# A change to a kernel

A Trainium2 kernel in Tile. Each change is traced through the code before it is run; then its result is given, and at the end why.

## The inputs

From the reference program:

~~~python
D_MODEL = 1024
BATCH = 1
SEQ = 256
DEPTH = 2
N_HEADS = 8
HEAD_DIM = 128
N_KV_HEADS = 2
Q_PER_KV = N_HEADS // N_KV_HEADS
ATTN_WIDTH = N_HEADS * HEAD_DIM
KV_WIDTH = N_KV_HEADS * HEAD_DIM
IDX_HEADS = 8
IDX_DIM = 64
TOPK_MAX = 256
Q_BLOCK = 128
ROPE_THETA = 500000.0
ROPE_FRACTION = 4
SSD_EXPAND = 2
SSD_INNER = SSD_EXPAND * D_MODEL
SSD_HEAD_DIM = 64
SSD_HEADS = SSD_INNER // SSD_HEAD_DIM
SSD_GROUPS = 4
SSD_HEADS_PER_GROUP = SSD_HEADS // SSD_GROUPS
SSD_STATE = 128
SSD_CONV = 4
SSD_CHUNK = 128
SSD_CONV_DIM = SSD_INNER + 2 * SSD_GROUPS * SSD_STATE
FFN_DIM = 2816
FFN_CONV = 3
NORM_EPS = 1e-6
IN_SPLITS = (ATTN_WIDTH, KV_WIDTH, KV_WIDTH, IDX_HEADS * IDX_DIM, IDX_DIM, IDX_HEADS,
             SSD_INNER, SSD_CONV_DIM, SSD_HEADS, D_MODEL, D_MODEL)
IN_COLS = (ATTN_WIDTH + 2 * KV_WIDTH + IDX_HEADS * IDX_DIM + IDX_DIM + IDX_HEADS
           + SSD_INNER + SSD_CONV_DIM + SSD_HEADS + 2 * D_MODEL)
kernel_name = 'hybrid_dsa_ssd_convffn'
~~~

The reference program's inputs, by name, type and shape:

~~~text
x: float32 [1, 256, 1024]
norm_mix_w: float32 [2, 1024]
w_in: float32 [2, 1024, 9320]
ssd_conv_w: float32 [2, 4, 3072]
ssd_conv_b: float32 [2, 3072]
ssd_dt_bias: float32 [2, 32]
ssd_a_log: float32 [2, 32]
ssd_d: float32 [2, 32]
ssd_norm_w: float32 [2, 2048]
w_proj_attn: float32 [2, 1024, 1024]
w_proj_ssd: float32 [2, 2048, 1024]
w_out: float32 [2, 1024, 1024]
norm_ffn_w: float32 [2, 1024]
ffn_w_up: float32 [2, 1024, 5632]
ffn_conv_w: float32 [2, 3, 5632]
ffn_conv_b: float32 [2, 5632]
ffn_w_down: float32 [2, 2816, 1024]
norm_final_w: float32 [1024]
~~~

## The kernel

This version passes the check below.

~~~python
from contextlib import ExitStack
import numpy as np
import concourse.bass as bass
import concourse.tile as tile
from concourse import mybir
from concourse._compat import with_exitstack
F32 = mybir.dt.float32
F32R = mybir.dt.float32r
I32 = mybir.dt.int32
AF = mybir.ActivationFunctionType
OP = mybir.AluOpType
AX = mybir.AxisListType
PSUM = bass.MemoryType.PSUM
DRAM = bass.MemoryType.DRAM
P = 128
L = 2
T = 256
D = 1024
KD = D // P
NH = 8
NF = 22
XT = 24
EPS = 1e-6
SCALE = 128 ** -0.5
FILL = -3.0e38
TAKEN = -3.4e38
BIG = 1.0e30
TOPK = 64
RAW_BUFS = 5
SPLIT_BUFS = 3
_SMALL = {}
_n = 0
for _name, _w in (("nmw", L * KD), ("nfw", L * KD), ("nlw", KD), ("cw", L * 4 * XT), ("cb", L * XT),
                  ("dsk", L * 16), ("snw", L * 16), ("fw", L * 3 * 2 * NF), ("fb", L * 2 * NF),
                  ("dtb", L * 32), ("alog", L * 32)):
    _SMALL[_name] = (_n, _w)
    _n += _w
SMALL_W = _n
EARLY = {2: (12, "z0", "z1"), 3: (9, "z2", "z3"), 0: (6, "s0", "s1"), 1: (5, "s2", "s3"),
         4: (4, "x0", "x1"), 5: (3, "x2", "x3"), 6: (5, "ths", "ths"), 7: (12, "Xt", "pT")}
EARLY_MIX = {2: (20, "big0", "big0"), 3: (18, "big1", "big1"), 4: (16, "hxh", "hxh"), 5: (14, "hxl", "hxl"),
             6: (12, "ths", "ths"), 7: (10, "Xt", "pT")}
EARLY_FIRST = {}
ROPE_W = 16 * 2 + 16 * 2 + 8 * 2 + 8 * 2
@with_exitstack
def hybrid_kernel(ctx: ExitStack, tc: tile.TileContext, a: dict, out: bass.AP):
    nc = tc.nc
    const = ctx.enter_context(tc.tile_pool(name="const", bufs=1))
    wraw = ctx.enter_context(tc.tile_pool(name="wraw", bufs=RAW_BUFS))
    wsp = ctx.enter_context(tc.tile_pool(name="wsp", bufs=SPLIT_BUFS))
    act = ctx.enter_context(tc.tile_pool(name="act", bufs=1))
    tmp = ctx.enter_context(tc.tile_pool(name="tmp", bufs=2))
    psum = ctx.enter_context(tc.tile_pool(name="psum", bufs=2, space=PSUM))
    dram = ctx.enter_context(tc.tile_pool(name="dram", bufs=1, space=DRAM))
    def pst(tag, shape, bufs):
        t = psum.tile([P, 512], F32, name=tag, tag=tag, bufs=bufs)
        n = int(np.prod(shape[1:]))
        v = t[:shape[0], :n]
        if len(shape) == 3:
            v = v.rearrange("p (a b) -> p a b", a=shape[1])
        return v
    chunks, order, early = [], [], {}
    def add(src, b=8, c=128):
        order.append(len(chunks))
        chunks.append((src, b, c))
    def make_early(base, tiles):
        for e, (back, t0, t1) in tiles.items():
            early[base + e] = (t0, t1)
            if base:
                order.remove(base + e)
                order.insert(order.index(base - back) + 1, base + e)
    bases = []
    for l in range(L):
        bases.append(len(chunks))
        for c in range(2):
            for j in range(4):
                add(a["wi"][l, c, j], 2, 308)
        for c in range(3):
            for j in range(4):
                add(a["wq"][l, c, j], 2, 512)
        for i in range(8):
            add(a["wx"][l, i])
        for n in range(8):
            add(a["wx"][l, 8 + 2 * n])
            add(a["wx"][l, 9 + 2 * n])
            add(a["wgs"][l, n])
        for n in range(8):
            add(a["wga"][l, n])
            add(a["wpa"][l, n])
        for i in range(16):
            add(a["wz"][l, i])
        for j in range(8):
            add(a["wp1"][l, j])
        for n in range(4):
            add(a["wp2"][l, n, :, 0:8])
            add(a["wp2"][l, n, :, 8:16])
        for j in range(4):
            add(a["wo1"][l, j])
        for j in range(4):
            add(a["wo2"][l, j])
        for j in range(4):
            add(a["wu1"][l, j])
        for j in range(40):
            add(a["wu2"][l, j])
        for j in range(11):
            add(a["wd1"][l, j])
        for n in range(4):
            add(a["wd2"][l, n, :, 0:8])
            add(a["wd2"][l, n, :, 8:16])
            add(a["wd2"][l, n, :, 16:22], 6)
        make_early(len(chunks) - 12 - 11 - 44, EARLY)
    for base in bases:
        make_early(base, EARLY_MIX if base else {**EARLY_MIX, **EARLY_FIRST})
    st = {"cur": 0, "prep": 0, "dma": 0, "now": 0, "mm": None}
    lanes = {"norm": [], "attn": [], "scan": []}
    def side(lane, gen, delay):
        lanes[lane].append([st["now"] + delay, gen])
    def side_step(lane):
        q = lanes[lane]
        with tc.issue_after(st["mm"].ins):
            d = next(q[0][1], None)
        if d is None:
            q.pop(0)
        else:
            q[0][0] = st["now"] + d
    def side_steps():
        st["now"] += 1
        for lane, q in lanes.items():
            if q and q[0][0] <= st["now"]:
                side_step(lane)
    def finish(lane):
        while lanes[lane]:
            side_step(lane)
    raws, splits = {}, {}
    def load_some():
        while st["dma"] < len(order) and st["dma"] < st["prep"] + RAW_BUFS:
            i = order[st["dma"]]
            src, b, c = chunks[i]
            r = wraw.tile([P, 8 * 128], F32, name="raw", tag="raw")
            nc.sync.dma_start(r[:, :b * c].rearrange("p (b c) -> p b c", b=b), src)
            raws[i] = r[:, :b * c]
            st["dma"] += 1
    def split_tiles(j):
        if j in early:
            t0, t1 = early[j]
            if t0 == t1:
                t = act.tile([P, 2, 8 * 128], F32R, name=f"e{t0}", tag=t0)
                return [t[:, 0], t[:, 1]]
            return [(tmp if t in ("Xt", "pT") else act).tile([P, 8 * 128], F32R, name=f"e{t}", tag=t, bufs=1)
                    for t in (t0, t1)]
        return [wsp.tile([P, 8 * 128], F32R, name=t, tag=t) for t in ("whi", "wlo")]
    def take():
        i = st["cur"]
        with tc.high_priority():
            load_some()
            while st["prep"] < len(order):
                j = order[st["prep"]]
                if j not in early and sum(k not in early for k in splits) == SPLIT_BUFS:
                    break
                src, b, c = chunks[j]
                hi, lo = (t[:, :b * c] for t in split_tiles(j))
                r = raws.pop(j)
                nc.scalar.copy(out=hi, in_=r)
                nc.vector.tensor_sub(lo, r, hi.bitcast(F32))
                splits[j] = [t.rearrange("p (b c) -> p b c", b=b) for t in (hi, lo)]
                st["prep"] += 1
                load_some()
        st["cur"] += 1
        if st["mm"] is not None:
            side_steps()
        return splits.pop(i)
    ones = const.tile([P, P], F32, name="ones")
    nc.vector.memset(ones, 1.0)
    warm = const.tile([P, 1], F32, name="warm")
    nc.scalar.activation(warm, ones[:, 0:1], AF.Exp)
    small = const.tile([P, SMALL_W], F32, name="small")
    nc.scalar.dma_start(small[:, :L * KD], a["small"][:, :L * KD])
    xT = act.tile([P, KD, T], F32, name="xT")
    for k in range(0, KD, 2):
        nc.scalar.dma_start(xT[:, k:k + 2, :], a["x"][:, k:k + 2, :])
    nc.gpsimd.dma_start(small[:, L * KD:], a["small"][:, L * KD:])
    ident = const.tile([P, P], F32, name="ident")
    nc.gpsimd.dma_start(ident, a["ident"])
    tri = const.tile([P, P], F32, name="tri")
    nc.gpsimd.dma_start(tri, a["tri"])
    rope = const.tile([P, 2, ROPE_W], F32, name="rope")
    nc.gpsimd.dma_start(rope, a["rope"])
    cmask = const.tile([P, P], F32, name="cmask")
    nc.gpsimd.dma_start(cmask, a["cmask"])
    neg = const.tile([P, P], F32, name="neg")
    nc.vector.tensor_scalar(neg, cmask, -FILL, FILL, op0=OP.mult, op1=OP.add)
    def sm(name, l=None, n=None):
        o, w = _SMALL[name]
        v = small[:, o:o + w]
        if l is not None:
            v = v[:, l * (w // L):(l + 1) * (w // L)]
        return v
    half = const.tile([P, L * 5 * XT], F32, name="half")
    o0 = _SMALL["cw"][0]
    nc.vector.tensor_scalar(half, small[:, o0:o0 + L * 5 * XT], 0.5, None, op0=OP.mult)
    def cw(l, j, i):
        o = l * 4 * XT + j * XT + i
        return half[:, o:o + 1]
    def cb(l, i):
        o = L * 4 * XT + l * XT + i
        return half[:, o:o + 1]
    def fw(l, j, i):
        o = _SMALL["fw"][0] + l * 3 * 2 * NF + j * 2 * NF + i
        return small[:, o:o + 1]
    def fb(l, i):
        o = _SMALL["fb"][0] + l * 2 * NF + i
        return small[:, o:o + 1]
    def col(name, l, i):
        return sm(name, l)[:, i:i + 1]
    def rsqrt_col(src, n, scale, eps):
        m = tmp.tile([P, 8], F32, name="nm", tag="nm", bufs=2)[:, :n]
        y = tmp.tile([P, 8], F32, name="ny", tag="ny", bufs=3)[:, :n]
        t = tmp.tile([P, 8], F32, name="nt", tag="nt", bufs=2)[:, :n]
        nc.vector.tensor_scalar(m, src, scale, eps, op0=OP.mult, op1=OP.add)
        nc.vector.tensor_scalar(y.bitcast(I32), m.bitcast(I32), -0.5, float(0x5f3759df), op0=OP.mult, op1=OP.add)
        for _ in range(3):
            nc.vector.tensor_mul(t, y, y)
            nc.vector.scalar_tensor_tensor(t, t, -0.5, m, op0=OP.mult, op1=OP.mult)
            nc.vector.scalar_tensor_tensor(y, t, 1.5, y, op0=OP.add, op1=OP.mult)
        return y
    def diagonal(cols):
        dg = tmp.tile([P, 2, P], F32, name="dg", tag="dg", bufs=1)
        for c in range(2):
            nc.vector.tensor_scalar(dg[:, c, :], ident, cols[:, c:c + 1], None, op0=OP.mult)
        return dg
    def row_of(dg, ptag, pbufs, tag):
        ps = pst(ptag, [P, T], pbufs)
        nc.tensor.matmul(ps, ones, dg.rearrange("p a b -> p (a b)"), start=True, stop=True)
        r = tmp.tile([P, T], F32, name=tag, tag=tag, bufs=1)
        nc.scalar.copy(out=r, in_=ps)
        return r
    class Normed:
        def __init__(self, nw, split=True):
            self.nw = nw
            self.acc = tmp.tile([P, T], F32, name="ssq", tag="ssq", bufs=3)
            if split:
                self.h = [act.tile([P, 4, T], F32R, name=f"uh{i}", tag=t) for i, t in enumerate(("Bm", "Cm"))]
                self.l = [act.tile([P, 4, T], F32R, name=f"ul{i}", tag=t) for i, t in enumerate(("lg0", "lg1"))]
            self.split = split
        def hi(self, k):
            return self.h[k // 4][:, k % 4, :]
        def lo(self, k):
            return self.l[k // 4][:, k % 4, :]
        def ready(self, k):
            x = xT[:, k, :]
            if self.split:
                w = self.nw[:, k:k + 1]
                nc.scalar.activation(self.hi(k), x, AF.Copy, scale=w)
                nc.vector.scalar_tensor_tensor(self.lo(k), x, w, self.hi(k).bitcast(F32),
                                               op0=OP.mult, op1=OP.subtract)
            if k == 0:
                nc.scalar.activation(self.acc, x, AF.Square)
            else:
                sq = tmp.tile([P, T], F32, name="sq", tag="sq", bufs=2)
                nc.scalar.activation(sq, x, AF.Square)
                nc.gpsimd.tensor_add(self.acc, self.acc, sq)
        def scaled(self):
            h = act.tile([P, KD, T], F32R, name="hxh", tag="hxh")
            l = act.tile([P, KD, T], F32R, name="hxl", tag="hxl")
            for k in range(KD):
                t = tmp.tile([P, T], F32, name="ht", tag="ct", bufs=3)
                nc.vector.scalar_tensor_tensor(t, xT[:, k, :], self.nw[:, k:k + 1], self.row, op0=OP.mult, op1=OP.mult)
                nc.scalar.copy(out=h[:, k, :], in_=t)
                nc.vector.tensor_sub(l[:, k, :], t, h[:, k, :].bitcast(F32))
            return (lambda k: h[:, k, :]), (lambda k: l[:, k, :])
        def factor(self):
            ps = pst("sb", [P, 2], 2)
            for c in range(2):
                nc.tensor.matmul(ps[:, c:c + 1], self.acc[:, c * P:(c + 1) * P], ones[:, 0:1], start=True, stop=True)
            with tc.high_priority():
                self.cols = rsqrt_col(ps, 2, 1.0 / D, EPS)
                dg = diagonal(self.cols)
            yield 1
            self.row = row_of(dg, "sb", 2, "rrow")
    def acc_tile():
        return pst("acc", [P, T], 4)
    def feed(ps, w, hi, lo, ks, first, last):
        for j, k in enumerate(ks):
            f, e = first and j == 0, last and j == len(ks) - 1
            nc.tensor.matmul(ps, w[0][:, j, :], hi(k), start=f, stop=False)
            nc.tensor.matmul(ps, w[0][:, j, :], lo(k), start=False, stop=False)
            st["mm"] = nc.tensor.matmul(ps, w[1][:, j, :], hi(k), start=False, stop=e)
    def k_outer(n_pairs, hi, lo):
        pss = [acc_tile() for _ in range(4)]
        for j in range(n_pairs):
            wh, wl = take()
            wh = wh.rearrange("p (k n) c -> p k n c", k=2)
            wl = wl.rearrange("p (k n) c -> p k n c", k=2)
            for kk in range(2):
                for n in range(4):
                    feed(pss[n], (wh[:, kk, n:n + 1, :], wl[:, kk, n:n + 1, :]), hi, lo, [2 * j + kk],
                         j == 0 and kk == 0, j == n_pairs - 1 and kk == 1)
        return pss
    def n_outer(parts):
        ps = acc_tile()
        for i, (hi, lo, ks) in enumerate(parts):
            feed(ps, take(), hi, lo, ks, i == 0, i == len(parts) - 1)
        return ps
    nrm = Normed(sm("nmw", 0))
    for k in range(KD):
        nrm.ready(k)
    side("norm", nrm.factor(), 2)
    for l in range(L):
        tok = [act.tile([P, 8 * T], F32, name=f"big{t}", tag=f"big{t}")[:, :1856] for t in range(2)]
        V = [act.tile([P, T], F32, name=f"V{t}", tag=f"V{t}") for t in range(2)]
        wd = act.tile([P, 2, 40], F32, name="wd", tag="wd")
        def rotate(v, t, heads, dim, rot, o):
            h = rot // 2
            x = v.rearrange("p (h d) -> p h d", h=heads)
            cc = rope[:, t, o:o + rot][:, None, :].to_broadcast([P, heads, rot])
            sn = rope[:, t, o + rot:o + rot + h][:, None, :].to_broadcast([P, heads, h])
            sp = rope[:, t, o + rot + h:o + 2 * rot][:, None, :].to_broadcast([P, heads, h])
            r = tmp.tile([P, 160 * 2], F32, name="rot", tag="rot", bufs=2)[:, :heads * rot]
            r = r.rearrange("p (h d) -> p h d", h=heads)
            nc.vector.tensor_mul(r[:, :, 0:h], x[:, :, h:rot], sn)
            nc.vector.tensor_mul(r[:, :, h:rot], x[:, :, 0:h], sp)
            nc.vector.tensor_mul(x[:, :, 0:rot], x[:, :, 0:rot], cc)
            nc.vector.tensor_add(x[:, :, 0:rot], x[:, :, 0:rot], r)
        qiT = act.tile([P, 4, T], F32, name="qiT", tag="s0")
        kk4 = act.tile([P, 4, T], F32, name="kk4", tag="s1")
        kiT, kT = kk4[:, 0, :], kk4[:, 1:3, :]
        qT = [act.tile([P, 4, T], F32, name=f"qT{g}", tag=f"s{2 + g}") for g in range(2)]
        bias = [act.tile([P, (b + 1) * P], F32, name=f"bias{b}", tag=f"bias{b}") for b in range(2)]
        def index_stage():
            for t in range(2):
                s = slice(t * P, (t + 1) * P)
                rotate(tok[t][:, 0:576], t, 9, 64, 16, 64)
                kd = tmp.tile([P, 2, 64], F32, name="kd", tag="kd", bufs=1)
                nc.vector.tensor_copy(kd, tok[t][:, 512:576][:, None, :].to_broadcast([P, 2, 64]))
                yield 1
                ps = pst("sa", [P, 4, P], 2)
                for i in range(4):
                    nc.tensor.transpose(ps[:, i, :], tok[t][:, i * P:(i + 1) * P], ident)
                nc.scalar.copy(out=qiT[:, :, s], in_=ps)
                ps = pst("sa", [P, P], 2)
                nc.tensor.transpose(ps, kd.rearrange("p a b -> p (a b)"), ident)
                nc.scalar.copy(out=kiT[:, s], in_=ps)
            for b in range(2):
                yield 1
                yield from choose(b)
        def choose(b):
            qs = slice(b * P, (b + 1) * P)
            nk = (b + 1) * P
            dg = slice(b * P, nk)
            sc = tmp.tile([P, T], F32, name="sc", tag="sc", bufs=1)[:, :nk]
            for h in range(0, 8, 4):
                if h:
                    yield 1
                pss = [pst("sa", [P, 2, nk], 2) for _ in range(2)]
                for i in range(2):
                    for e in range(2):
                        hs = slice(e * 64, (e + 1) * 64)
                        nc.tensor.matmul(pss[e][:, i, :], qiT[hs, h // 2 + i, qs], kiT[hs, :nk], start=True, stop=True)
                for e in range(2):
                    rl = tmp.tile([P, 2 * T], F32, name="rl", tag="w2", bufs=2)[:, :2 * nk]
                    rl = rl.rearrange("p (a b) -> p a b", a=2)
                    nc.scalar.activation(rl, pss[e], AF.Relu)
                    for i in range(2):
                        hd = h + 2 * i + e
                        w = wd[:, b, hd:hd + 1]
                        if hd:
                            nc.vector.scalar_tensor_tensor(sc, rl[:, i, :], w, sc, op0=OP.mult, op1=OP.add)
                            continue
                        nc.vector.scalar_tensor_tensor(sc[:, dg], rl[:, i, dg], w, neg, op0=OP.mult, op1=OP.add)
                        if b:
                            nc.vector.tensor_scalar(sc[:, :P], rl[:, i, :P], w, None, op0=OP.mult)
            for i in range(TOPK // 8):
                m8 = tmp.tile([P, 8], F32, name="m8", tag="m8", bufs=2)
                nc.vector.max(out=m8, in_=sc)
                nc.vector.match_replace(out=sc, in_to_replace=m8, in_values=sc, imm_value=TAKEN)
            nc.vector.tensor_scalar(bias[b], sc, TAKEN, None, op0=OP.is_equal)
            nc.vector.tensor_mul(bias[b][:, dg], bias[b][:, dg], cmask)
            nc.vector.tensor_scalar(bias[b], bias[b], BIG, -BIG, op0=OP.mult, op1=OP.add)
        def heads_stage(o, n, dst):
            for t in range(2):
                rotate(tok[t][:, o:o + n * P], t, n, P, 32, 0)
            yield 1
            for t in range(2):
                ps = pst("sa", [P, n, P], 2)
                for i in range(n):
                    nc.tensor.transpose(ps[:, i, :], tok[t][:, o + i * P:o + (i + 1) * P], ident)
                nc.scalar.copy(out=dst[:, :, t * P:(t + 1) * P], in_=ps)
        dt = act.tile([P, 2, 32], F32, name="dt", tag="dt")
        dA = act.tile([P, 2, 32], F32, name="dA", tag="dA")
        Pc = act.tile([P, 2, 32], F32, name="Pc", tag="Pc")
        nP = act.tile([P, 2, 32], F32, name="nP", tag="nP")
        dec = act.tile([P, 32], F32, name="dec", tag="dec")
        prd = dram.tile([32, 2, P], F32, name=f"prd{l}")
        def decay_stage():
            def f64(tag):
                return tmp.tile([P, 2, 32], F32, name=tag, tag=tag, bufs=1)
            xd, u, z, z2, pl = f64("xd"), f64("u"), f64("z"), f64("z2"), f64("pl")
            ea = tmp.tile([P, 32], F32, name="ea", tag="ea", bufs=1)
            nc.scalar.activation(ea, sm("alog", l), AF.Exp)
            nc.vector.tensor_add(xd, wd[:, :, 8:40], sm("dtb", l)[:, None, :].to_broadcast([P, 2, 32]))
            nc.vector.scalar_tensor_tensor(u, xd, -1.0, xd, op0=OP.mult, op1=OP.min)
            nc.scalar.activation(u, u, AF.Exp)
            nc.vector.tensor_scalar(z, u, 2.0, None, op0=OP.add)
            nc.vector.reciprocal(z, z)
            nc.vector.tensor_mul(z, z, u)
            nc.vector.tensor_mul(z2, z, z)
            nc.vector.tensor_scalar(pl, z2, 2.0 / 17, None, op0=OP.mult)
            for n in range(15, 1, -2):
                nc.vector.scalar_tensor_tensor(pl, pl, 2.0 / n, z2, op0=OP.add, op1=OP.mult)
            nc.vector.scalar_tensor_tensor(pl, pl, 2.0, z, op0=OP.add, op1=OP.mult)
            nc.vector.scalar_tensor_tensor(dt, xd, 0.0, pl, op0=OP.max, op1=OP.add)
            nc.vector.tensor_mul(dA, dt, ea[:, None, :].to_broadcast([P, 2, 32]))
            yield 2
            ps = pst("sb", [P, 3, 32], 2)
            for c in range(2):
                nc.tensor.matmul(ps[:, c, :], tri, dA[:, c, :], start=True, stop=True)
            nc.tensor.matmul(ps[:, 2, :], ones, dA[:, 0, :], start=True, stop=True)
            nc.vector.tensor_copy(Pc, ps[:, 0:2, :])
            nc.vector.tensor_scalar(nP, Pc, -1.0, None, op0=OP.mult)
            nc.vector.tensor_sub(dec, Pc[:, 0, :], ps[:, 2, :])
            nc.scalar.activation(dec, dec, AF.Exp)
            ps = pst("sb", [32, 2, P], 2)
            for c in range(2):
                nc.tensor.matmul(ps[:, c, :], dA[:, c, :], tri, start=True, stop=True)
            pr = tmp.tile([32, 2, P], F32, name="pr", tag="rot", bufs=2)
            nc.scalar.copy(out=pr, in_=ps)
            nc.gpsimd.dma_start(prd, pr)
        for c in range(5):
            n = 308 if c < 2 else 512
            pss = [pst("acc", [P, n], 4) for _ in range(2)]
            for j in range(4):
                wh, wl = take()
                for kk in range(2):
                    k = 2 * j + kk
                    f, e = k == 0, k == KD - 1
                    for t in range(2):
                        s = slice(t * P, (t + 1) * P)
                        nc.tensor.matmul(pss[t], nrm.hi(k)[:, s], wh[:, kk, :], start=f, stop=False)
                        nc.tensor.matmul(pss[t], nrm.hi(k)[:, s], wl[:, kk, :], start=False, stop=False)
                        st["mm"] = nc.tensor.matmul(pss[t], nrm.lo(k)[:, s], wh[:, kk, :], start=False, stop=e)
            for t in range(2):
                r = nrm.cols[:, t:t + 1]
                if c == 0:
                    nc.scalar.activation(tok[t][:, 0:308], pss[t], AF.Copy, scale=r)
                elif c == 1:
                    nc.scalar.activation(tok[t][:, 308:576], pss[t][:, 0:268], AF.Copy, scale=r)
                    nc.scalar.activation(wd[:, t, :], pss[t][:, 268:308], AF.Copy, scale=r)
                elif c == 2:
                    nc.scalar.activation(tok[t][:, 1600:1856], pss[t][:, 0:256], AF.Copy, scale=r)
                    nc.scalar.activation(V[t], pss[t][:, 256:512], AF.Copy, scale=r)
                else:
                    o = 576 + (c - 3) * 512
                    nc.scalar.activation(tok[t][:, o:o + 512], pss[t], AF.Copy, scale=r)
            if c == 1:
                side("attn", index_stage(), 1)
                side("scan", decay_stage(), 1)
            elif c == 2:
                side("attn", heads_stage(1600, 2, kT), 1)
            elif c > 2:
                side("attn", heads_stage(576 + (c - 3) * 512, 4, qT[c - 3]), 1)
        finish("norm")
        hi, lo = nrm.scaled()
        aH = [act.tile([P, 4, T], F32R, name=f"aH{g}", tag=f"z{g}") for g in range(2)]
        aL = [act.tile([P, 4, T], F32R, name=f"aL{g}", tag=f"z{2 + g}") for g in range(2)]
        lgs, pTs = {}, {}
        def weights(b, g):
            qs, nk = slice(b * P, (b + 1) * P), (b + 1) * P
            lg = act.tile([P, 4 * T], F32, name="lg", tag=f"lg{g}")[:, :4 * nk]
            lg = lgs[b, g] = lg.rearrange("p (a b) -> p a b", a=4)
            for h in range(0, 4, 2):
                ps = pst("sa", [P, 2, nk], 2)
                for e in range(2):
                    nc.tensor.matmul(ps[:, e, :], qT[g][:, h + e, qs], kT[:, g, :nk], start=True, stop=True)
                nc.vector.scalar_tensor_tensor(lg[:, h:h + 2, :], ps, SCALE,
                                               bias[b][:, None, :].to_broadcast([P, 2, nk]),
                                               op0=OP.mult, op1=OP.add)
            mx = tmp.tile([P, 4], F32, name="mx", tag="mx", bufs=2)
            nc.vector.tensor_reduce(mx, lg, axis=AX.X, op=OP.max, negate=True)
            su = tmp.tile([P, 4], F32, name="su", tag="su", bufs=2)
            for h in range(4):
                nc.scalar.activation(lg[:, h, :], lg[:, h, :], AF.Exp, bias=mx[:, h:h + 1],
                                     accum_out=su[:, h:h + 1])
            nc.vector.reciprocal(su, su)
            for h in range(4):
                nc.scalar.activation(lg[:, h, :], lg[:, h, :], AF.Copy, scale=su[:, h:h + 1])
        def weights_t(b, g):
            pT = pTs[b, g] = tmp.tile([P, 2, 4, P], F32, name="pT", tag="pT", bufs=1)
            for kt in range(b + 1):
                ps = pst("sa", [P, 4, P], 2)
                for h in range(4):
                    nc.tensor.transpose(ps[:, h, :], lgs[b, g][:, h, kt * P:(kt + 1) * P], ident)
                nc.scalar.copy(out=pT[:, kt], in_=ps)
        def values(b, g):
            qs = slice(b * P, (b + 1) * P)
            ps = pst("sa", [P, 4, P], 2)
            for kt in range(b + 1):
                nc.tensor.matmul(ps, V[kt][:, g * P:(g + 1) * P], pTs[b, g][:, kt], start=kt == 0, stop=kt == b)
            nc.scalar.copy(out=aH[g][:, :, qs], in_=ps)
            nc.vector.tensor_sub(aL[g][:, :, qs], ps, aH[g][:, :, qs].bitcast(F32))
        def attention():
            weights(0, 0)
            yield 2
            weights(0, 1)
            yield 2
            weights_t(0, 0)
            yield 2
            values(0, 0)
            weights(1, 0)
            yield 2
            weights_t(0, 1)
            yield 2
            values(0, 1)
            weights(1, 1)
            yield 2
            weights_t(1, 0)
            yield 2
            values(1, 0)
            yield 2
            weights_t(1, 1)
            yield 2
            values(1, 1)
        side("attn", attention(), 1)
        def conv_tile(i, dst):
            ps = n_outer([(hi, lo, range(KD))])
            v = tmp.tile([P, T], F32, name="cv", tag="cv", bufs=3)
            nc.scalar.activation(v, ps, AF.Identity, scale=cw(l, 3, i), bias=cb(l, i))
            for j in range(1, 4):
                nc.vector.scalar_tensor_tensor(v[:, j:], ps[:, :T - j], cw(l, 3 - j, i), v[:, j:],
                                               op0=OP.mult, op1=OP.add)
            th = tmp.tile([P, T], F32, name="ct", tag="ct", bufs=3)
            nc.scalar.activation(th, v, AF.Tanh)
            nc.vector.scalar_tensor_tensor(dst, th, 1.0, v, op0=OP.add, op1=OP.mult)
        def gate(t):
            ps = n_outer([(hi, lo, range(KD))])
            nc.scalar.activation(t, ps, AF.Tanh, scale=0.5)
            return t
        ths = act.tile([P, KD, T], F32, name="ths", tag="ths")
        Bm = act.tile([P, 4, T], F32, name="Bm", tag="Bm")
        Cm = act.tile([P, 4, T], F32, name="Cm", tag="Cm")
        xs = [None] * 4
        for g in range(4):
            conv_tile(16 + g, Bm[:, g, :])
            conv_tile(20 + g, Cm[:, g, :])
        def scan(g):
            heads = slice(8 * g, 8 * g + 8)
            bc = act.tile([P, 8, 2, P], F32, name="bc", tag=f"big{g % 2}")
            nc.gpsimd.dma_start(bc.rearrange("p a b c -> p (a b c)"),
                                prd[heads].rearrange("a b c -> (a b c)")[None, :].to_broadcast([P, 8 * T]))
            yield 1
            cbm = tmp.tile([P, 2, P], F32, name="cbm", tag="cbm", bufs=2)
            Xt = tmp.tile([P, 2, 8, 64], F32, name="Xt", tag="Xt", bufs=1)
            def turn(c):
                ps = pst("sb", [P, 4, P], 2)
                for i in range(4):
                    nc.tensor.transpose(ps[:, i, :], xs[g][:, i, c * P:(c + 1) * P], ident)
                nc.vector.tensor_mul(Xt[:, c], ps.rearrange("p a (b c) -> p (a b) c", b=2),
                                     dt[:, c, heads][:, :, None].to_broadcast([P, 8, 64]))
            def decays(c):
                E = bc[:, :, c, :]
                for h in range(8):
                    nc.scalar.activation(E[:, h, :], E[:, h, :], AF.Relu, bias=nP[:, c, 8 * g + h:8 * g + h + 1])
                nc.scalar.activation(E, E, AF.Exp, scale=-1.0)
            def masked(c):
                E = bc[:, :, c, :]
                nc.vector.tensor_mul(E, E, cbm[:, c, :][:, None, :].to_broadcast([P, 8, P]))
            def within(c):
                ps = pst("sb", [P, 4, P], 2)
                for h in range(8):
                    nc.tensor.matmul(ps[64 * (h % 2):64 * (h % 2) + 64, h // 2, :], Xt[:, c, h, :], bc[:, h, c, :],
                                     start=True, stop=True)
                for i in range(4):
                    y = xs[g][:, i, c * P:(c + 1) * P]
                    nc.vector.scalar_tensor_tensor(y, y, col("dsk", l, 4 * g + i), ps[:, i, :], op0=OP.mult, op1=OP.add)
            ps = pst("sb", [P, 2, P], 2)
            for c in range(2):
                s = slice(c * P, (c + 1) * P)
                nc.tensor.matmul(ps[:, c, :], Bm[:, g, s], Cm[:, g, s], start=True, stop=True)
            nc.vector.tensor_mul(cbm, ps, tri[:, None, :].to_broadcast([P, 2, P]))
            turn(0)
            Xd = tmp.tile([P, 8, 64], F32, name="Xd", tag="w2", bufs=2)
            nc.vector.tensor_mul(Xd, Xt[:, 0], dec[:, heads][:, :, None].to_broadcast([P, 8, 64]))
            decays(0)
            yield 1
            turn(1)
            ps = pst("sb", [P, P], 2)
            nc.tensor.transpose(ps, Bm[:, g, 0:P], ident)
            bt = tmp.tile([P, P], F32, name="bt", tag="bt", bufs=1)
            nc.scalar.copy(out=bt, in_=ps)
            masked(0)
            eo = tmp.tile([P, 4, P], F32, name="eo", tag="w2", bufs=2)
            bv = bc.rearrange("p (a e) b c -> p a e b c", e=2)
            for e in range(2):
                hs = slice(64 * e, 64 * e + 64)
                nc.scalar.activation(eo[hs], bv[hs, :, e, 1, :], AF.Exp, scale=-1.0)
            decays(1)
            yield 1
            ps = pst("sb", [P, 512], 2)
            nc.tensor.matmul(ps, bt, Xd.rearrange("p a b -> p (a b)"), start=True, stop=True)
            stt = tmp.tile([P, 4, P], F32, name="stt", tag="w2", bufs=2)
            nc.scalar.copy(out=stt, in_=ps.rearrange("p (a b) -> p a b", a=4))
            within(0)
            masked(1)
            yield 1
            ps = pst("sb", [P, 4, P], 2)
            for i in range(4):
                nc.tensor.matmul(ps[:, i, :], stt[:, i, :], Cm[:, g, P:T], start=True, stop=True)
            nc.vector.tensor_mul(eo, ps, eo)
            yield 1
            within(1)
            nc.vector.tensor_add(xs[g][:, :, P:T], xs[g][:, :, P:T], eo)
        for g in range(4):
            xs[g] = act.tile([P, 4, T], F32, name=f"xs{g}", tag=f"x{g}")
            for i in range(4):
                conv_tile(4 * g + i, xs[g][:, i, :])
                if i % 2:
                    gate(ths[:, 2 * g + i // 2, :])
            side("scan", scan(g), 1)
        finish("attn")
        mgs = [act.tile([P, 4, T], F32, name=f"mg{g}", tag=f"lg{g}") for g in range(2)]
        mg = [mgs[n // 4][:, n % 4, :] for n in range(8)]
        for n in range(8):
            th = gate(tmp.tile([P, T], F32, name="gv", tag="cv", bufs=3))
            ps = n_outer([(lambda k: aH[k // 4][:, k % 4, :], lambda k: aL[k // 4][:, k % 4, :], range(8))])
            nc.vector.scalar_tensor_tensor(mg[n], th, 1.0, ps, op0=OP.add, op1=OP.mult)
        bH, bL = [None] * 4, [None] * 4
        def gated_norm(g, y, acc):
            ps = pst("sb", [P, 2], 2)
            for c in range(2):
                nc.tensor.matmul(ps[:, c:c + 1], acc[:, c * P:(c + 1) * P], ones[:, 0:1], start=True, stop=True)
            with tc.high_priority():
                dg = diagonal(rsqrt_col(ps, 2, 1.0 / 512, 4 * EPS))
            yield 1
            row = row_of(dg, "sb", 2, "grow")
            bH[g] = act.tile([P, 4, T], F32R, name=f"bH{g}", tag=f"x{g}")
            bL[g] = act.tile([P, 4, T], F32R, name=f"bL{g}", tag=f"s{g}")
            for i in range(4):
                nc.vector.scalar_tensor_tensor(y[:, i, :], y[:, i, :], col("snw", l, 4 * g + i), row,
                                               op0=OP.mult, op1=OP.mult)
                nc.scalar.copy(out=bH[g][:, i, :], in_=y[:, i, :])
                nc.vector.tensor_sub(bL[g][:, i, :], y[:, i, :], bH[g][:, i, :].bitcast(F32))
        finish("scan")
        for g in range(4):
            y = act.tile([P, 4, T], F32, name=f"y{g}", tag=f"z{g}")
            for i in range(4):
                ps = n_outer([(hi, lo, range(KD))])
                th = tmp.tile([P, T], F32, name="zt", tag="ct", bufs=3)
                nc.scalar.activation(th, ps, AF.Tanh, scale=0.5)
                nc.vector.scalar_tensor_tensor(y[:, i, :], th, 1.0, ps, op0=OP.add, op1=OP.mult)
                nc.vector.tensor_mul(y[:, i, :], y[:, i, :], xs[g][:, i, :])
                sq = tmp.tile([P, T], F32, name="sq", tag="sq", bufs=2)
                if i == 0:
                    acc = tmp.tile([P, T], F32, name="ssq", tag="ssq", bufs=3)
                    nc.scalar.activation(acc, y[:, i, :], AF.Square)
                else:
                    nc.scalar.activation(sq, y[:, i, :], AF.Square)
                    nc.gpsimd.tensor_add(acc, acc, sq)
            side("norm", gated_norm(g, y, acc), 3)
        mH = act.tile([P, KD, T], F32R, name="mH", tag="big0")
        mL = act.tile([P, KD, T], F32R, name="mL", tag="big1")
        bh = lambda k: bH[k // 4][:, k % 4, :]
        bl = lambda k: bL[k // 4][:, k % 4, :]
        def merge(n, ps):
            t = ths[:, n, :]
            nc.vector.scalar_tensor_tensor(t, t, 1.0, ps, op0=OP.add, op1=OP.mult)
            nc.vector.tensor_add(mg[n], mg[n], t)
            nc.scalar.copy(out=mH[:, n, :], in_=mg[n])
            nc.vector.tensor_sub(mL[:, n, :], mg[n], mH[:, n, :].bitcast(F32))
        for n, ps in enumerate(k_outer(8, bh, bl)):
            merge(n, ps)
        for n in range(4, 8):
            merge(n, n_outer([(bh, bl, range(0, 8)), (bh, bl, range(8, 16))]))
        mh = lambda k: mH[:, k, :]
        ml = lambda k: mL[:, k, :]
        nrm = Normed(sm("nfw", l))
        def residual(n, ps, scale):
            nc.vector.scalar_tensor_tensor(xT[:, n, :], ps, scale, xT[:, n, :], op0=OP.mult, op1=OP.add)
            nrm.ready(n)
        for n, ps in enumerate(k_outer(4, mh, ml)):
            residual(n, ps, 0.5)
        for n in range(4, 8):
            residual(n, n_outer([(mh, ml, range(8))]), 0.5)
        side("norm", nrm.factor(), 2)
        tags = [f"{t}{g}" for t in "szx" for g in range(4)]
        fH = [act.tile([P, 4, T], F32R, name=f"fH{g}", tag=tags[2 * g]) for g in range(6)]
        fL = [act.tile([P, 4, T], F32R, name=f"fL{g}", tag=tags[2 * g + 1]) for g in range(6)]
        def ffn_conv(uu, i):
            v = tmp.tile([P, T], F32, name="cv", tag="cv", bufs=3)
            nc.scalar.activation(v, uu, AF.Identity, scale=fw(l, 2, i), bias=fb(l, i))
            for j in range(1, 3):
                nc.vector.scalar_tensor_tensor(v[:, j:], uu[:, :T - j], fw(l, 2 - j, i), v[:, j:],
                                               op0=OP.mult, op1=OP.add)
            return v
        def pair(i, pg, pv):
            g = ffn_conv(pg, i)
            sg = tmp.tile([P, T], F32, name="ct", tag="ct", bufs=3)
            nc.scalar.activation(sg, g, AF.Silu)
            v = ffn_conv(pv, NF + i)
            nc.vector.tensor_mul(v, v, sg)
            h = fH[i // 4][:, i % 4, :]
            nc.scalar.copy(out=h, in_=v)
            nc.vector.tensor_sub(fL[i // 4][:, i % 4, :], v, h.bitcast(F32))
        def times_factor(ps):
            t = tmp.tile([P, T], F32, name="cu", tag="cu", bufs=4)
            nc.vector.tensor_mul(t, ps, nrm.row)
            return t
        pss = k_outer(4, nrm.hi, nrm.lo)
        finish("norm")
        us = [times_factor(ps) for ps in pss]
        hi, lo = nrm.scaled()
        pair(0, us[0], us[1])
        pair(1, us[2], us[3])
        for i in range(2, 4):
            pg = times_factor(n_outer([(nrm.hi, nrm.lo, range(8))]))
            pair(i, pg, times_factor(n_outer([(nrm.hi, nrm.lo, range(8))])))
        for i in range(4, NF):
            pg = n_outer([(hi, lo, range(8))])
            pv = n_outer([(hi, lo, range(8))])
            pair(i, pg, pv)
        fh = lambda k: fH[k // 4][:, k % 4, :]
        fl = lambda k: fL[k // 4][:, k % 4, :]
        last = l == L - 1
        nrm = Normed(sm("nlw") if last else sm("nmw", l + 1), not last)
        for n, ps in enumerate(k_outer(11, fh, fl)):
            residual(n, ps, 1.0)
        for n in range(4, 8):
            ps = n_outer([(fh, fl, range(0, 8)), (fh, fl, range(8, 16)), (fh, fl, range(16, 22))])
            residual(n, ps, 1.0)
        side("norm", nrm.factor(), 3)
    finish("norm")
    for k in range(KD):
        nc.vector.scalar_tensor_tensor(xT[:, k, :], xT[:, k, :], nrm.nw[:, k:k + 1], nrm.row,
                                       op0=OP.mult, op1=OP.mult)
    for k in range(0, KD, 4):
        nc.sync.dma_start(out[:, k:k + 4, :], xT[:, k:k + 4, :])
def _n_outer(w):
    l, k, n = w.shape
    return np.ascontiguousarray(w.reshape(l, k // P, P, n // P, P).transpose(0, 3, 2, 1, 4))
def _k_outer(w):
    l, k, n = w.shape
    return np.ascontiguousarray(w.reshape(l, k // 256, 2, P, n // P, P).transpose(0, 1, 3, 2, 4, 5)
                                ).reshape(l, k // 256, P, 2 * n // P, P)
def _wide(w, n):
    l, k, m = w.shape
    return np.ascontiguousarray(w.reshape(l, k // 256, 2, P, m // n, n).transpose(0, 4, 1, 3, 2, 5))
def _feat(v):
    v = np.asarray(v)
    v = v.reshape(*v.shape[:-1], v.shape[-1] // P, P)
    return np.moveaxis(v, -1, 0).reshape(P, -1)
def _rope():
    def table(rot):
        inv = np.float32(500000.0) ** (-np.arange(0, rot, 2, dtype=np.float32) / np.float32(rot))
        ang = np.arange(T, dtype=np.float32)[:, None] * inv.astype(np.float32)[None, :]
        c, s = np.cos(ang), np.sin(ang)
        return np.concatenate([c, c, -s, s], axis=1)
    t = np.concatenate([table(32), table(16)], axis=1).astype(np.float32)
    return np.ascontiguousarray(t.reshape(2, P, ROPE_W).transpose(1, 0, 2))
def kernel(**inputs):
    import concourse.bacc as bacc
    from concourse.bass_utils import run_bass_kernel_spmd
    i = {k: np.asarray(v) for k, v in inputs.items()}
    w = i["w_in"]
    up = i["ffn_w_up"].reshape(L, D, 2, NF, P).transpose(0, 1, 3, 2, 4).reshape(L, D, 2 * NF * P)
    arrays = {
        "x": np.ascontiguousarray(i["x"][0].reshape(T, KD, P).transpose(2, 1, 0)),
        "wi": _wide(np.concatenate([w[:, :, 1536:2120], w[:, :, 7240:7272]], axis=2), 308),
        "wq": _wide(w[:, :, 0:1536], 512)[:, [2, 0, 1]],
        "wx": _n_outer(w[:, :, 4168:7240])[:, [16, 20, 17, 21, 18, 22, 19, 23] + list(range(16))],
        "wz": _n_outer(w[:, :, 2120:4168]),
        "wga": _n_outer(w[:, :, 7272:8296]),
        "wgs": _n_outer(w[:, :, 8296:9320]),
        "wpa": _n_outer(i["w_proj_attn"]),
        "wp1": _k_outer(i["w_proj_ssd"][:, :, :512]),
        "wp2": _n_outer(i["w_proj_ssd"][:, :, 512:]),
        "wo1": _k_outer(i["w_out"][:, :, :512]),
        "wo2": _n_outer(i["w_out"][:, :, 512:]),
        "wu1": _k_outer(up[:, :, :512]),
        "wu2": _n_outer(up[:, :, 512:]),
        "wd1": _k_outer(i["ffn_w_down"][:, :, :512]),
        "wd2": _n_outer(i["ffn_w_down"][:, :, 512:]),
        "small": np.concatenate([
            _feat(i["norm_mix_w"]), _feat(i["norm_ffn_w"]), _feat(i["norm_final_w"]),
            _feat(i["ssd_conv_w"]), _feat(i["ssd_conv_b"]), _feat(np.repeat(i["ssd_d"], 64, axis=1)),
            _feat(i["ssd_norm_w"]), _feat(i["ffn_conv_w"]), _feat(i["ffn_conv_b"]),
            np.broadcast_to(i["ssd_dt_bias"].reshape(1, -1), (P, L * 32)),
            np.broadcast_to(i["ssd_a_log"].reshape(1, -1), (P, L * 32))], axis=1),
        "ident": np.eye(P, dtype=np.float32),
        "tri": np.triu(np.ones((P, P), np.float32)),
        "cmask": np.tril(np.ones((P, P), np.float32)),
        "rope": _rope(),
    }
    nc = bacc.Bacc("TRN2", target_bir_lowering=False, num_devices=1)
    feeds, args = {}, {}
    for name, v in arrays.items():
        v = np.ascontiguousarray(v)
        feeds[f"in_{name}_dram"] = v
        args[name] = nc.dram_tensor(f"in_{name}_dram", v.shape, mybir.dt.from_np(v.dtype), kind="ExternalInput").ap()
    out = nc.dram_tensor("out_0_dram", (P, KD, T), F32, kind="ExternalOutput").ap()
    with tile.TileContext(nc, schedule_with_timeline_sim=True) as tc:
        hybrid_kernel(tc, args, out)
    r = run_bass_kernel_spmd(nc, [feeds], core_ids=[0])
    y = np.asarray(r.results[0]["out_0_dram"])
    return np.ascontiguousarray(y.transpose(2, 1, 0)).reshape(1, T, D)
~~~

## The check

Each version is built for the chip and then run in the instruction-level simulator with its race detector on. The run must end, and the outputs must be finite and agree with the reference within bounds. A version can fail by a data race, a semaphore race, a deadlock, NaN or inf, wrong values, a read of memory that it has not written, or a refusal by the build. The simulator fills memory that was never written with NaN and refuses most reads of bytes that still belong to an earlier tile. Tile gives a tile its slot at its first write; tiles of one tag take their slots in the order in which the code first writes them, while other ready work may be reordered; a deadlock over slots is found when the kernel is built.

## Change 1, to the kernel above

~~~diff
--- before.py
+++ after.py
@@ -41,6 +41,7 @@
 EARLY_MIX = {2: (20, "big0", "big0"), 3: (18, "big1", "big1"), 4: (16, "hxh", "hxh"), 5: (14, "hxl", "hxl"),
              6: (12, "ths", "ths"), 7: (10, "Xt", "pT")}
 EARLY_FIRST = {}
+EARLY_CONV = {}
 ROPE_W = 16 * 2 + 16 * 2 + 8 * 2 + 8 * 2
 @with_exitstack
 def hybrid_kernel(ctx: ExitStack, tc: tile.TileContext, a: dict, out: bass.AP):
@@ -66,7 +67,7 @@
     def make_early(base, tiles):
         for e, (back, t0, t1) in tiles.items():
             early[base + e] = (t0, t1)
-            if base:
+            if base > e:
                 order.remove(base + e)
                 order.insert(order.index(base - back) + 1, base + e)
     bases = []
@@ -111,6 +112,7 @@
         make_early(len(chunks) - 12 - 11 - 44, EARLY)
     for base in bases:
         make_early(base, EARLY_MIX if base else {**EARLY_MIX, **EARLY_FIRST})
+        make_early(base + 20, EARLY_CONV)
     st = {"cur": 0, "prep": 0, "dma": 0, "now": 0, "mm": None}
     lanes = {"norm": [], "attn": [], "scan": []}
     def side(lane, gen, delay):
@@ -388,7 +390,6 @@
         dt = act.tile([P, 2, 32], F32, name="dt", tag="dt")
         dA = act.tile([P, 2, 32], F32, name="dA", tag="dA")
         Pc = act.tile([P, 2, 32], F32, name="Pc", tag="Pc")
-        nP = act.tile([P, 2, 32], F32, name="nP", tag="nP")
         dec = act.tile([P, 32], F32, name="dec", tag="dec")
         prd = dram.tile([32, 2, P], F32, name=f"prd{l}")
         def decay_stage():
@@ -416,7 +417,6 @@
                 nc.tensor.matmul(ps[:, c, :], tri, dA[:, c, :], start=True, stop=True)
             nc.tensor.matmul(ps[:, 2, :], ones, dA[:, 0, :], start=True, stop=True)
             nc.vector.tensor_copy(Pc, ps[:, 0:2, :])
-            nc.vector.tensor_scalar(nP, Pc, -1.0, None, op0=OP.mult)
             nc.vector.tensor_sub(dec, Pc[:, 0, :], ps[:, 2, :])
             nc.scalar.activation(dec, dec, AF.Exp)
             ps = pst("sb", [32, 2, P], 2)
@@ -558,11 +558,12 @@
             def decays(c):
                 E = bc[:, :, c, :]
                 for h in range(8):
-                    nc.scalar.activation(E[:, h, :], E[:, h, :], AF.Relu, bias=nP[:, c, 8 * g + h:8 * g + h + 1])
-                nc.scalar.activation(E, E, AF.Exp, scale=-1.0)
+                    nc.scalar.activation(E[:, h, :], E[:, h, :], AF.Exp, scale=-1.0,
+                                         bias=Pc[:, c, 8 * g + h:8 * g + h + 1])
             def masked(c):
                 E = bc[:, :, c, :]
-                nc.vector.tensor_mul(E, E, cbm[:, c, :][:, None, :].to_broadcast([P, 8, P]))
+                nc.vector.scalar_tensor_tensor(E, E, 1.0, cbm[:, c, :][:, None, :].to_broadcast([P, 8, P]),
+                                               op0=OP.min, op1=OP.mult)
             def within(c):
                 ps = pst("sb", [P, 4, P], 2)
                 for h in range(8):
~~~

### Trace

1. The diff in order.
 - Adds `EARLY_CONV = {}`, a module constant.
 - `make_early` tests `if base > e:` in place of `if base:`; this touches the weight chunk `order`.
 - Adds `make_early(base + 20, EARLY_CONV)` for each base.
 - Removes tile `nP` (tag "nP", [P,2,32], 256 B per partition) and the VectorE `tensor_scalar` that filled it from `Pc`.
 - `decays(c)`: eight `Relu` with bias `nP` and one `Exp` over E become eight `Exp` with `scale=-1.0` and bias `Pc[:, c, 8*g+h]`.
 - `masked(c)`: `tensor_mul` becomes `scalar_tensor_tensor` with `op0=OP.min`, scalar 1.0, then `mult` by `cbm`.

2. Does the new test change the chunk order? One layer adds 8+12+8+24+16+16+8+8+4+4+4+40+11+12 = 175 chunks, so `bases` is [0, 175]. The FFN calls use `len(chunks) - 67`, which is 108 and 283. Keys of `EARLY` run from 0 to 7, so `base > e` holds for all of them, as `if base` did. With base 0 and keys 2 to 7, `0 > e` is false, as before. With base 175 it is true. Each entry takes the same branch.

3. Does the call at base + 20 do anything? It passes bases 20 and 195 with an empty dictionary, so the loop over `tiles.items()` makes no trip. `early` and `order` are unchanged, and so are prefetch order and the slots of tags "raw", "whi" and "wlo".

4. Does any reader of `nP` remain? The printed names are its creation, its fill in `decay_stage` and the bias in `decays`; all three go. The replacement `Pc` is written under that name by `nc.vector.tensor_copy(Pc, ps[:, 0:2, :])` in `decay_stage`, and covers [P, 2, 32]. The bias column for c = 0, g = 0, h = 0 is 0; for a middle g = 2, h = 3 it is 19; for g = 3, h = 7 it is 31. All lie inside the 32 written columns.

5. Is that write before the first read, and does the longer life of `Pc` close a cycle? `decay_stage` is queued on lane "scan" after c == 1, ahead of `scan(0)`, and lanes pop their generators in order. Tile's tracked dependency makes ScalarE wait for the VectorE copy. `Pc` has one slot under tag "Pc"; layer 1 writes it first in its own `decay_stage`, after `finish("scan")` of layer 0 has issued every `decays`. The readers being waited for come earlier in the code and need nothing from layer 1's `Pc`. No slot cycle arises.

6. Is the algebra right? The Trainium skill's ScalarE page gives ACTIVATE as `func(scale * in + bias)`. Let s be the partition (source token) and t the free index. `bc` holds P_t, from `dA` against `tri`, sent through `prd` and broadcast; `Pc` holds P_s. The old code gave exp(-max(P_t - P_s, 0)). The new code gives exp(P_s - P_t), then min with 1, which is exp(min(P_s - P_t, 0)). These are the same function. At t = s a rounding difference between the two matmuls that form P gives about 1, capped at 1. The affine is still one fused operation, so no extra rounding enters.

7. Can the unclamped exponential overflow? `dA` is softplus times exp(a_log), hence positive, so P rises with the token. For t < s the argument is positive, up to P_127 - P_0, a sum of 127 terms. With an average `dA` above about 0.7 it exceeds 88.7 and fp32 Exp gives +inf. The distributions of `ssd_a_log` and `ssd_dt_bias` are not printed, so this can be neither shown nor excluded; it is plausible for some heads.

8. Where would such an inf go? E is `bc[:, :, c, :]`, in place. The next reader is `masked(c)`: min(inf, 1.0) = 1.0, then times `cbm`. `cbm` is `ps * tri`, with tri[s, t] = 0 for t < s and finite scores, so the product is 0. Since `min` comes before `mult`, inf * 0 is never formed. No NaN follows from the arithmetic, and `within` multiplies finite values. The inf would be transient in SBUF; the check as stated asks that outputs be finite.

9. Does anyone else read E between `decays` and `masked`? In order: `decays(0)`, yield, `turn(1)`, the transpose of Bm, `masked(0)`, then `eo` from `bv[hs, :, e, 1, :]`, then `decays(1)`. With e = 0 and 1, `eo` reads chunk 1 only, which still holds the raw P_t; `decays(1)` follows on the same ScalarE queue with Tile's write-after-read dependency. `within(0)` comes after `masked(0)`, and `within(1)` after `masked(1)` and two yields. The unmasked E reaches neither matmul.

10. Are the operands legal? The activation's input and output are `E[:, h, :]`, [128, 128] in SBUF, with a [128, 1] fp32 bias. In `scalar_tensor_tensor`, in0 and out are E [128, 8, 128] and in1 is `cbm` broadcast over 8, all fp32, in SBUF, starting at partition 0. The VectorE page's hang condition on two SBUF inputs in different quadrants is not met. Output and first input name the same addresses element for element, and two SBUF tensor inputs leave no port to split one tensor's halves. `min` is already used as an ALU op in `decay_stage`.

11. What waits went with the removed lines? Those of the VectorE negation, whose reader now depends on the `Pc` copy. The removed whole-E Exp separated the Relus from `masked`; now `masked` depends on eight Exp writes to the same tile, all tracked. SBUF shrinks by 256 B per partition.

12. Weighing: the chunk hunks do nothing, the exponent change is an identity, and orders are tracked. The riskiest new access is the read of a possibly infinite E in `masked`, closed by `op0=OP.min` with 1.0 ahead of the multiply by the zero in `cbm`. What remains is a check that objects to an intermediate inf, which the stated check on outputs does not require. The forecast is a pass.

Verdict before the run: it passes the check (chance of passing: 75 in 100).

### Result

The version produced NaN or inf.

~~~text
NonfiniteError: dt.float32@bc_1529_set:[[2048, 128], [1, 128]]_acted has 3 nonfinite elements, 0.018310546875%
~~~

## Trying a fix

Step 7 found the overflow. The output is `E[:, h, :]` of `bc`: the row step 2048 is 8·2·128, and 3 of 128·128 elements are 0.018310546875%. The run stops at that ACTIVATE's write, so `min` in `masked` comes too late; a clamp must precede `Exp`.

~~~diff
--- before.py
+++ after.py
@@ -558,4 +558,6 @@
             def decays(c):
                 E = bc[:, :, c, :]
+                nc.vector.scalar_tensor_tensor(E, E, 0.0, Pc[:, c, heads][:, :, None].to_broadcast([P, 8, P]),
+                                               op0=OP.max, op1=OP.max)
                 for h in range(8):
                     nc.scalar.activation(E[:, h, :], E[:, h, :], AF.Exp, scale=-1.0,
~~~

The prefix sums P_t and P_s are nonnegative, so E becomes max(P_t, P_s) and the fused argument `Pc` - E is at most 0; `Exp` cannot overflow. Causal entries keep their values and masked ones are multiplied by zero. The added VectorE write waits for the DMA, and in chunk 1 for the `eo` reads; both are earlier in the code. No tile is added. The small remaining risk is a refusal of the broadcast operand, whose form `dt` already uses. Chance of passing: 93 in 100.

The patched version passed the check.

The pass confirms that, with the exponent kept at or below 0, `Exp` writes nothing that the check refuses; the patched version was not run on a chip. The patch removes the inf itself, keeping `nP` out and the bias in `Exp`. By the code, `masked` would have left the same values without it, so it meets the check's rule and should change nothing in the outputs. It gives up a clamp-free `decays`: one VectorE pass per chunk now precedes all eight activations. A clamp per head inside the loop, against the `Pc` column, should also serve; it was not run.

## Why change 1 failed

The rule comes from the message: an infinite intermediate that an ACTIVATE writes already fails. Before the change, `AF.Relu` ahead of `AF.Exp` kept the exponent from being positive, masked entries included.

On a chip (not run), `min` with 1.0 precedes the product with `cbm`, whose entries there are zero. By the code, inf or a huge value both become 1, then 0. Likely only the checker objects.

The trace in hindsight. Steps 7 and 8 reached the place: step 7 allows for the overflow, and step 8 says "The inf would be transient in SBUF; the check as stated asks that outputs be finite." Step 12 then rests the forecast on that.

What was assumed is that only final outputs are examined. The check also lists "NaN or inf" as a failure without limiting it to outputs, and the message shows that a transient inf counts.

Step 7 also left the size open. A mean `dA` of about 0.7 over 127 steps is enough, and a single head in either layer suffices. Step 6 treated moving the clamp behind `Exp` as an identity, which is true of the value after `min`, even from an inf, but not of the intermediate that `Exp` writes.

Steps 2 and 3 on the chunk hunks, step 5 on the `Pc` reads and step 10 on the operands stand.

To carry over. When a clamp moves from before an Exp to after it, bound the exponent over every element computed, masked ones included; under this check an inf that the Exp writes in an intermediate tile fails even if the next instruction would remove it.
